# A change to a kernel

A Trainium2 kernel in raw Bass. Each change is traced through the code before it is run; then its result is given, and at the end why.

## The inputs

From the reference program:

~~~python
D_MODEL = 1024
BATCH = 1
SEQ = 512
DEPTH = 2
DEC_BATCH = 8
DEC_SEQ = 4
PAST_LEN = 4096
PAGE_SIZE = 128
D_FF = 2816
ML_HEADS = 4
ML_DK = 128
ML_DV = D_MODEL // ML_HEADS
GLA_HEADS = 4
GLA_DK = 128
GLA_DV = D_MODEL // GLA_HEADS
GLA_RANK = 16
GLA_TAU = 16.0
LRU_WIDTH = D_MODEL
LRU_BLOCKS = 8
LRU_BW = LRU_WIDTH // LRU_BLOCKS
LRU_C = 8.0
CONV_W = 4
CHUNK = 64
N_BRANCH = 3
EPS = 1e-6
ML_QK = ML_HEADS * ML_DK
GLA_QK = GLA_HEADS * GLA_DK
SPLITS = (ML_QK, ML_QK, D_MODEL, D_MODEL, 2 * ML_HEADS, GLA_QK, GLA_QK, D_MODEL, D_MODEL, GLA_RANK, LRU_WIDTH, LRU_WIDTH, N_BRANCH * D_MODEL)
D_IN = ML_QK * 2 + D_MODEL * 2 + 2 * ML_HEADS + GLA_QK * 2 + D_MODEL * 2 + GLA_RANK + LRU_WIDTH * 2 + N_BRANCH * D_MODEL
kernel_name = 'hybrid_mlstm_gla_rglru_macaron_step'
F32 = jnp.float32
~~~

The reference program's inputs, by name, type and shape:

~~~text
x_prompt: float32 [1, 512, 1024]
x_sample: float32 [8, 4, 1024]
state_mlstm_C: float32 [2, 8, 4, 256, 128]
state_mlstm_n: float32 [2, 8, 4, 128]
state_mlstm_m: float32 [2, 8, 4]
state_gla_S: float32 [2, 8, 4, 128, 256]
state_lru_h: float32 [2, 8, 1024]
state_lru_conv: float32 [2, 8, 3, 1024]
norm_ffn1: float32 [2, 1024]
w_ffn1_in: float32 [2, 1024, 5632]
w_ffn1_out: float32 [2, 2816, 1024]
norm_mix: float32 [2, 1024]
w_in: float32 [2, 1024, 11288]
b_ml_if: float32 [2, 8]
g_ml_norm: float32 [2, 1024]
w_gla_lr2: float32 [2, 16, 512]
b_gla_gate: float32 [2, 512]
g_gla_norm: float32 [2, 1024]
w_conv: float32 [2, 4, 1024]
b_conv: float32 [2, 1024]
w_lru_a: float32 [2, 8, 128, 128]
b_lru_a: float32 [2, 1024]
w_lru_i: float32 [2, 8, 128, 128]
b_lru_i: float32 [2, 1024]
lru_lambda: float32 [2, 1024]
w_out: float32 [2, 1024, 1024]
norm_ffn2: float32 [2, 1024]
w_ffn2_in: float32 [2, 1024, 5632]
w_ffn2_out: float32 [2, 2816, 1024]
norm_final: float32 [1024]
~~~

## The kernel

This version passes the check below. Parts that the changes do not touch are left out, as marked.

~~~python
from contextlib import ExitStack
import concourse.bass as bass
from concourse import mybir
F32 = mybir.dt.float32
F32R = mybir.dt.float32r
I32 = mybir.dt.int32
ALU = mybir.AluOpType
ACT = mybir.ActivationFunctionType
ds = bass.ds
P = 128
D = 1024
KT = D // P
DEPTH = 2
T = 512
SEQS, TS = 8, 4
NS = SEQS * TS
N = T + NS
HALF = N // 2
FF = 2816
HEADS = 4
DK = 128
DV = D // HEADS
C = 128
NC = T // C
EPS = 1e-6
NEG = -1e30
LEVELS = [64, 32, 16, 8, 4, 2, 1]
NL = len(LEVELS)
NLS = 2
FF_HALVES = [12, 10]
assert sum(FF_HALVES) * P == FF
W_SLOT = 2048
FFN_BLOCKS = sum(FF_HALVES) + 2 * KT
FFN_TILES = 2 * sum(FF_HALVES) + 2 * KT
HEAD_BLOCKS, HEAD_TILES = 4, 8
LRU_BLOCKS, LRU_TILES = 3, 6
MIX_BLOCKS = 2 * HEADS * HEAD_BLOCKS + KT // 2 * LRU_BLOCKS
GATE_TILES = 2
MIX_TILES = GATE_TILES + 2 * HEADS * HEAD_TILES + KT // 2 * LRU_TILES
OUT_BLOCKS, OUT_TILES = KT // 2, KT
BLK_MIX = FFN_BLOCKS
BLK_OUT = BLK_MIX + MIX_BLOCKS
BLK_FFN2 = BLK_OUT + OUT_BLOCKS
LAYER_BLOCKS = BLK_FFN2 + FFN_BLOCKS
TILE_MIX = FFN_TILES
TILE_OUT = TILE_MIX + MIX_TILES
TILE_FFN2 = TILE_OUT + OUT_TILES
LAYER_TILES = TILE_FFN2 + FFN_TILES
V_MIX, V_FFN2, V_NEXT, V_GML, V_GGLA = 0, 8, 16, 24, 32
V_CONV, V_BCONV, V_BA, V_BI, V_LAM, V_BGLA = 40, 72, 80, 88, 96, 104
V_COLS = 108
V_FIRST = DEPTH * V_COLS
V_ALL = V_FIRST + KT
GATE_W = KT * P
STORES = 2 + HEADS * 3 + HEADS * 2 + 4
def spread(ap, dim, n):
    shape = list(ap.shape)
    shape[dim] = n
    return ap.broadcast_to(shape)
class Chain:
    def __init__(self, eng, sem, ready):
        self.eng, self.sem, self.ready, self.n = eng, sem, ready, 0
        self.spare = eng.alloc_register(f"{sem.name}_spare")
        eng.reg_mov(self.spare, 1)
    def hold(self):
        self.eng.reg_alu(self.spare, self.spare, 1, ALU.max)
    def end(self):
        self.eng.wait_ge(self.ready, self.spare)
    def restart(self):
        self.hold()
        self.eng.sem_clear(self.sem)
        self.n = 0
    def link(self, ins):
        self.n += 1
        ins.then_inc(self.sem, 1)
        self.eng.wait_ge(self.sem, self.n)
CONST_LOADS = 9
def trunk(nc, x_T, w_up1, w_down1, w_mix, w_gates, w_o, w_up2, w_down2, vec, b_if, w_lr2, w_ra, w_ri, consts, level_masks,
          m0, c0, n0, s0, h0, conv0, o_y, o_pc, o_pm, o_ps, o_ph, o_pconv,
          o_sc, o_sn, o_sm, o_ss, o_sh, o_sconv, rows_dram):
    with ExitStack() as ctx:
        def sb(name, shape, dt=F32, where=ctx):
            return where.enter_context(nc.sbuf_tensor(name, shape, dt))
        def sem(name):
            return ctx.enter_context(nc.semaphore(name))
# ... lines 86 to 89 left out
        wh = sb("wh", [P, 2, W_SLOT], F32R)
        wl = sb("wl", [P, 2, W_SLOT], F32R)
        gstage = sb("gstage", [P, GATE_W])
        V = sb("vectors", [P, V_ALL])
        ones = sb("ones", [P, P])
# ... lines 95 to 100 left out
        xg = sb("xg", [P, N])
# ... lines 102 to 130 left out
        val = sb("val", [P, NC + 1, DV + P], where=heads)
        seven = sb("seven", [P, NL, N], where=heads)
        wS = sb("wS", [P, N], where=heads)
        Kw = sb("Kw", [P, NC, P], where=heads)
        Kts = sb("Kts", [NS, P], where=heads)
        Kws = sb("Kws", [NS, SEQS, P], where=heads)
        Cst = sb("Cst", [P, NC, DV + P], where=heads)
        CS = sb("CS", [P, SEQS, DV], where=heads)
        nS = sb("nS", [P, 2, SEQS], where=heads)
        qn = sb("qn", [P, NS], where=heads)
        hsq = sb("hsq", [P, 2, N], where=heads)
        Hh = sb("Hh", [P, 2, N], where=heads)
# ... lines 143 to 145 left out
        lr2 = sb("lr2", [P, P], where=heads)
# ... lines 147 to 166 left out
        def psum(name, shape):
            return ctx.enter_context(nc.psum_tensor(name, shape, F32))
        pair = [psum("stream_a", [P, 2, 512]), psum("stream_b", [P, 2, 512])]
        Q = psum("mix", [P, 4, 512])
# ... lines 171 to 193 left out
        root_done = sem("root_done")
        head_samples = sem("head_samples")
# ... lines 196 to 201 left out
        a_cs = sem("a_state_loaded")
        a_si, a_exin, a_ex = sem("a_si"), sem("a_exp_in"), sem("a_exp")
        a_scores, a_kw, a_u, a_c = sem("a_scores"), sem("a_weights"), sem("a_update"), sem("a_state")
# ... lines 205 to 207 left out
        b_lr, b_cs = sem("b_lr_loaded"), sem("b_state_loaded")
        b_z, b_zin, b_ln, b_diff, b_exp = sem("b_z"), sem("b_z_in"), sem("b_ln"), sem("b_diff"), sem("b_exp")
        b_fac, b_ring, b_took = sem("b_factors"), sem("b_ring_full"), sem("b_ring_took")
        b_u, b_c, b_out, b_h = sem("b_update"), sem("b_state"), sem("b_out"), sem("b_h")
        b_us, b_sq, b_sqs, b_var = sem("b_sample_update"), sem("b_squares"), sem("b_square_sum"), sem("b_var")
# ... lines 213 to 220 left out
        RB, SI, EM, Ex = seven[:, 0:4, :], seven[:, 4, :], seven[:, 5, :], seven[:, 6, :]
        glr = xg[64:80, :]
        kh, bc, eb = sq, acc, sd
        rr, aa = sd, (sq, xg)
        def halves(ap):
            return ap.rearrange("p (a b) -> p a b", a=2)
        def banks(p):
            return p[:, :, 0:HALF]
        block = ctx.enter_context(nc.Block())
        @block.sync
        def _(sp):
            sp.dma_start(V[:], vec).then_inc(vec_loaded, 16)
            def load(n, slot, src):
                sp.wait_ge(split_done, n + 1)
                width = src.shape[1]
                sp.dma_start(stage[:, slot, 0:width], src).then_inc(block_loaded[slot], 16)
            def ffn(L, first, w_up, w_down, gates=False):
                n = L * LAYER_BLOCKS + first
                up = down = 0
# ... lines 240 to 268 left out
        def _(pool):
            pool.memset(eps_t[:], EPS)
            pool.memset(zero_t[:], 0.0)
            pool.memset(one_t[:], 1.0).then_inc(split_done, 2)
            pool.memset(rstdT[:], 1.0).then_inc(tile_done, 2)
            pool.memset(sdT[:], 1.0).then_inc(init_done, 1)
        @block.tensor
        def _(pe):
            def three_pass(out, lhs, rhs, first, last):
                (lh, ll), (rh, rl) = lhs, rhs
                for a, b, f, z in ((lh, rh, first, False), (ll, rh, False, False), (lh, rl, False, last)):
                    mm = [pe.matmul(out(h), a(h), b(h), start=f, stop=z) for h in range(2)]
                return mm[-1]
            def block_ready(n):
                pe.wait_ge(split_done, n + 3)
            def tile(t, slot, k_tiles, width, col, act=(xh, xl), weights=(wh, wl), late=None, fresh=None,
                     count=1, ks=None):
                p = pair[slot]
                ks = ks or range(k_tiles)
                if ks[0] == 0:
                    pe.wait_ge(tile_free, t + 1)
                for k in ks:
                    if late and k >= k_tiles - 2:
                        late(k_tiles - 1 - k)
                    if fresh is not None:
                        pe.wait_ge(acc_ready, fresh - (k_tiles - 1 - k))
                    c0_ = k * width + col
                    mm = three_pass(lambda h: p[:, h, 0:HALF],
                                    [lambda h, w=w: w[:, c0_:c0_ + P] for w in weights],
                                    [lambda h, a=a: a[:, k, h * HALF:(h + 1) * HALF] for a in act],
                                    k == 0, k == k_tiles - 1)
                if ks[-1] == k_tiles - 1:
                    mm.then_inc(tile_done, count)
            def norm_squares():
                pe.wait_ge(const_loaded, 16 * CONST_LOADS)
                for h in range(2):
                    mm = pe.matmul(Q[:, h, 0:HALF], ones[:], acc[:, h * HALF:(h + 1) * HALF], start=True, stop=True)
                return mm
            def ffn_in_block(L, n, t, j, norm=None):
                block_ready(n)
                tile(t, 0, KT, 2 * P, 0, weights=(wh[:, j], wl[:, j]), fresh=norm)
                if norm is not None:
                    pe.wait_ge(acc_ready, norm)
                    norm_squares().then_inc(norm_sum, 1)
                tile(t + 1, 1, KT, 2 * P, P, weights=(wh[:, j], wl[:, j]))
            def ffn(L, first, first_tile, h_base, norm):
# ... lines 315 to 317 left out
                for half, tiles in enumerate(FF_HALVES):
# ... lines 319 to 327 left out
                    with pe.Fori(0, KT // 2) as i:
                        for j in range(2):
                            block_ready(i * 2 + (n + j))
                            tile(i * 2 + (t + j), j, tiles, P, 0, act=(hh, hl), weights=(wh[:, j], wl[:, j]),
                                 late=lambda left: pe.wait_ge(h_done, hd - left))
                    n, t = n + KT, t + KT
            def value_tiles(t, j):
                for which, starts in enumerate(([c * C for c in range(NC)], [N - C])):
                    pe.wait_ge(tile_free, t + which + 1)
                    for c, tok in enumerate(starts):
                        out = pair[which][:, c // 2, c % 2 * DV:(c % 2 + 1) * DV]
                        for k in range(KT):
                            for a, b, f, z in ((xh, wh, k == 0, False), (xl, wh, False, False),
                                               (xh, wl, False, k == KT - 1)):
                                mm = pe.matmul(out, a[:, k, tok:tok + C], b[:, j, k * DV:(k + 1) * DV],
                                               start=f, stop=z)
                    mm.then_inc(tile_done, 1)
            def pair_block(n, t, j, after_first=None):
                block_ready(n)
                tile(t, 0, KT, 2 * P, 0, weights=(wh[:, j], wl[:, j]))
                if after_first:
                    after_first()
                tile(t + 1, 1, KT, 2 * P, P, weights=(wh[:, j], wl[:, j]))
            def gate_block(L):
                pe.wait_ge(gate_split, L + 1)
                tile(L * LAYER_TILES + (TILE_MIX + 1), 1, KT, P, 0, weights=(gwh, gwl), count=GATE_TILES,
                     fresh=L * (3 * KT) + 2 * KT)
                pe.wait_ge(acc_ready, L * (3 * KT) + 2 * KT)
                norm_squares()
                for c in range(NC + 1):
                    tok = c * C if c < NC else N - C
                    mm = pe.matmul(Q[:, 2, c:c + 1], acc[:, tok:tok + C], ones[:, 0:1], start=True, stop=True)
                mm.then_inc(norm_sum, 1)
            def sample_states(b_, v, out_col, lhs_of):
                for s_ in range(SEQS):
                    mm = pe.matmul(Q[:, b_, out_col + s_ * TS:out_col + (s_ + 1) * TS], lhs_of(s_, v),
                                   qs[:, T + s_ * TS:T + (s_ + 1) * TS], start=False, stop=s_ == SEQS - 1,
                                   skip_group_check=True)
                return mm
            def sample_updates(pair_, b_, done):
                for e in range(2):
                    mm = pe.matmul(Q[:, b_, e * DV:(e + 1) * DV], Kws[:, 2 * pair_ + e, :], val[0:NS, NC, 0:DV],
                                   start=True, stop=True)
                mm.then_inc(done, 1)
            def column_sum(src, b_, done):
                for h in range(2):
                    mm = pe.matmul(Q[:, b_ + h, 0:HALF], ones[:], src[:, h * HALF:(h + 1) * HALF], start=True, stop=True)
                mm.then_inc(done, 1)
            def mlstm_head(L, i):
                B = L * HEADS + i
# ... lines 378 to 383 left out
                pe.wait_ge(tile_free, t + 4)
                pe.wait_ge(root_done, L * (2 * HEADS) + i + 1)
                pe.wait_ge(head_samples, taken)
                for c in range(NC):
                    sl = slice(c * C, (c + 1) * C)
# ... lines 389 to 396 left out
                for c in range(NC + 1):
                    m = C if c < NC else NS
                    mm = pe.matmul(Q[0:m, 2, 200 + c:201 + c], RB[0:1, 3, c * C:c * C + m], ones[0:1, 0:1],
                                   start=True, stop=True)
                mm.then_inc(a_scores, 1)
                def updates():
                    pe.wait_ge(a_kw, B + 1)
                    for c in range(NC):
                        pe.matmul(Q[:, c, 0:DV + P], Kw[:, c, :], val[:, c, :], start=True, stop=True).then_inc(a_u, 1)
                pair_block(n + 2, t + 4, 0, updates)
                def over_chunks(v):
                    vs = slice(v * P, (v + 1) * P)
                    for c in range(NC):
                        sl = slice(c * C, (c + 1) * C)
                        mm = pe.matmul(Q[:, v, sl], val[:, c, vs], wS[:, sl], start=True, stop=c == 0)
                        if c:
                            mm = pe.matmul(Q[:, v, sl], Cst[:, c - 1, vs], qs[:, sl], start=False, stop=True)
                    return mm
                pe.wait_ge(a_c, B * NC + NC)
                over_chunks(2)
                pe.wait_ge(a_cs, B * 32 + 32)
                for v in range(3):
                    pe.matmul(Q[:, 3, v * NS:(v + 1) * NS], val[0:NS, NC, v * P:(v + 1) * P], wS[0:NS, sm],
                              start=True, stop=False, skip_group_check=True)
                    if v < 2:
                        sample_states(3, v, v * NS, lambda s_, v_: CS[:, s_, v_ * P:(v_ + 1) * P])
                pe.matmul(Q[:, 3, 2 * NS:3 * NS], ones[:], qn[:], start=False, stop=True, skip_group_check=True)
                pe.matmul(Q[:, 3, 3 * NS:3 * NS + SEQS], Kts[:], Ex[0:NS, T + TS - 1:N:TS],
                          start=True, stop=True).then_inc(a_den, 1)
                over_chunks(0)
                over_chunks(1).then_inc(a_out, 1)
                def mean():
                    pe.wait_ge(a_h, B + 1)
                    column_sum(wS, 0, a_mean)
                    sample_updates(0, 2, a_us)
                    sample_updates(1, 3, a_us)
                pair_block(n + 3, t + 6, 1, mean)
                pe.wait_ge(a_sqs, B + 1)
                column_sum(hsq[:, 0], 0, a_var)
                for e in (2, 3):
                    pe.wait_ge(head_samples, taken + (e - 1))
                    sample_updates(e, e, a_us)
            def gla_head(L, i):
                B = L * HEADS + i
                n = L * LAYER_BLOCKS + i * HEAD_BLOCKS + (BLK_MIX + HEADS * HEAD_BLOCKS)
                t = L * LAYER_TILES + i * HEAD_TILES + (TILE_MIX + GATE_TILES + HEADS * HEAD_TILES)
                pe.wait_ge(b_lr, B * 16 + 16)
                pe.wait_ge(root_done, L * (2 * HEADS) + HEADS + 1 + i)
                for h in range(2):
                    mm = pe.matmul(Q[:, h, 0:HALF], lr2[64:80, :], xg[64:80, h * HALF:(h + 1) * HALF],
                                   start=True, stop=True)
                mm.then_inc(b_z, 1)
                pair_block(n, t, 0)
                block_ready(n + 1)
                value_tiles(t + 2, 1)
                sm = slice(T, N)
                def ring(r):
                    if r >= 4:
                        pe.wait_ge(b_took, B * 10 + (r - 3))
                    return r % 4
                def scores():
                    pe.wait_ge(b_fac, B + 1)
# ... lines 459 to 472 left out
                    pe.matmul(Q[0:NS, q, 0:NS], kT[:, sm], qT[:, sm], start=True, stop=True)
                    for e in range(NLS):
                        lv = seven[:, NL - NLS + e, sm]
                        mm = pe.matmul(Q[0:NS, q, (e + 1) * NS:(e + 2) * NS], lv, lv, start=True, stop=True)
                    mm.then_inc(b_ring, 1)
                pair_block(n + 2, t + 4, 0, scores)
                pe.wait_ge(b_took, B * 10 + 10)
                for c in range(NC):
                    pe.matmul(Q[:, c, 0:DV], Kw[:, c, :], val[:, c, 0:DV], start=True, stop=True).then_inc(b_u, 1)
                def outputs():
                    pe.wait_ge(b_c, B * NC + NC)
                    pe.wait_ge(b_cs, B * 16 + 16)
                    for v in range(2):
                        pe.matmul(Q[:, 2, v * NS:(v + 1) * NS], val[0:NS, NC, v * P:(v + 1) * P], wS[0:NS, sm],
                                  start=True, stop=False, skip_group_check=True)
                        sample_states(2, v, v * NS, lambda s_, v_: CS[:, s_, v_ * P:(v_ + 1) * P])
                    for v in range(2):
                        vs = slice(v * P, (v + 1) * P)
                        for c in range(NC):
                            sl = slice(c * C, (c + 1) * C)
                            mm = pe.matmul(Q[:, v, sl], val[:, c, vs], wS[:, sl], start=True, stop=c == 0)
                            if c:
                                mm = pe.matmul(Q[:, v, sl], Cst[:, c - 1, vs], qs[:, sl], start=False, stop=True)
                    mm.then_inc(b_out, 1)
                    sample_updates(0, 3, b_us)
                pair_block(n + 3, t + 6, 1, outputs)
                taken = L * (8 * HEADS) + i * 4 + (4 * HEADS + 1)
                pe.wait_ge(b_sqs, B + 1)
                sample_updates(1, 2, b_us)
                pe.wait_ge(head_samples, taken + 1)
                sample_updates(2, 3, b_us)
                column_sum(hsq[:, 0], 0, b_var)
                pe.wait_ge(head_samples, taken + 2)
                sample_updates(3, 2, b_us)
            def lru_pair(L, i, j2):
                pr = L * (KT // 2) + i * 2 + j2
                n = L * LAYER_BLOCKS + i * 6 + (BLK_MIX + 2 * HEADS * HEAD_BLOCKS + 3 * j2)
                t = L * LAYER_TILES + i * 12 + (TILE_MIX + GATE_TILES + 2 * HEADS * HEAD_TILES + 6 * j2)
                def gates(j):
                    if j2 == 0 and j == 0:
                        pe.wait_ge(l_w, L * 64 + i * 32 + 32)
                    pe.wait_ge(l_xc, pr * 2 + (j + 1))
                    pe.wait_ge(l_sig, pr * 2 + (j + 1))
                    for w_, b_ in ((wra, 0), (wri, 2)):
                        for h in range(2):
                            mm = pe.matmul(Q[:, b_ + h, 0:HALF], w_[:, 2 * j2 + j, :], xc[:, j, h * HALF:(h + 1) * HALF],
                                           start=True, stop=True)
                    mm.then_inc(l_ri, 1)
                s0_ = j2 % 2
                pair_block(n, t, s0_)
                pair_block(n + 1, t + 2, 1 - s0_, lambda: gates(0))
                gates(1)
                pair_block(n + 2, t + 4, s0_)
            with pe.Fori(0, DEPTH) as L:
# ... lines 527 to 535 left out
                with pe.Fori(0, OUT_BLOCKS // 2) as i:
                    for j in range(2):
# ... lines 538 to 540 left out
                        for ks in (range(KT - 2), range(KT - 2, KT)) if j == 0 else (range(KT),):
                            for e in range(2):
                                tile(t + e, e, KT, 2 * P, e * P, act=(mh, ml), weights=(wh[:, j], wl[:, j]), ks=ks,
                                     late=lambda left: pe.wait_ge(m_ready, L * KT + (KT - left)))
                ffn(L, BLK_FFN2, TILE_FFN2, sum(FF_HALVES), L * (3 * KT) + 3 * KT)
            pe.wait_ge(acc_ready, DEPTH * 3 * KT + KT)
            norm_squares().then_inc(norm_sum, 1)
        @block.scalar
        def _(act):
            chain = Chain(act, act_chain, init_done)
            act.wait_ge(init_done, 1)
            for h in range(2):
                if h:
                    act.wait_ge(vec_loaded, 16)
                ks = slice(h * (KT // 2), (h + 1) * (KT // 2))
                act.dma_start(x[:, ks, :], x_T[:, ks, :]).then_inc(x_loaded[h], 16)
            col = 0
            for dst in (ident, ones, neg_p, neg_s, seqm, reset):
# ... lines 559 to 563 left out
            act.dma_start(m0t[:], m0).then_inc(const_loaded, 16)
            def ln_1p_exp_neg_abs(dst, src, done):
                chain.link(act.activation(dst, src, ACT.Abs))
                chain.link(act.activation(dst, dst, ACT.Exp, scale=-1.0))
                act.activation(dst, dst, ACT.Ln, bias=one_t[0:dst.shape[0], :]).then_inc(done, 1)
            def split_hi(nh, slot, through, width):
                act.wait_ge(block_loaded[slot], nh * 16 + 16)
                act.wait_ge(tile_done, through + 3)
                act.activation(wh[:, slot, 0:width], stage[:, slot, 0:width], ACT.Copy).then_inc(hi_done, 1)
            def high_part(m, g_col):
                act.activation(xh[:, m, :], x[:, m, :], ACT.Copy, scale=V[:, ds(g_col, 1)]).then_inc(xh_ready, 1)
            act.wait_ge(vec_loaded, 16)
            for m in range(KT):
# ... lines 577 to 581 left out
                if m in (0, 3):
                    first = m // 3
                    act.wait_ge(block_loaded[first], 16)
                    act.activation(wh[:, first, :], stage[:, first, :], ACT.Copy).then_inc(hi_done, 1)
            act.wait_ge(const_loaded, 16 * CONST_LOADS)
            for l in range(DEPTH):
                ln_1p_exp_neg_abs(c8[:, l * KT:(l + 1) * KT],
                                  V[:, l * V_COLS + V_LAM:l * V_COLS + V_LAM + KT], c8_in)
            def norm_root(k, tokens_too=False):
                act.wait_ge(norm_sum, k + 1)
                if tokens_too:
                    act.activation(sdT[:], Q[:, 2, 0:NC + 1], ACT.Sqrt, bias=eps_t[:], scale=1.0 / D)
                act.activation(halves(sd[:]), banks(Q[:, 0:2]), ACT.Sqrt, bias=eps_t[:],
                               scale=1.0 / D).then_inc(sd_ready, 1)
            def tile_taken(t):
                act.wait_ge(tile_free, t + 3)
            def squares(t, m, g_col):
                tile_taken(t)
                high_part(m, g_col)
                act.activation(sq[:], x[:, m, :], ACT.Square).then_inc(sq_ready, 1)
            def ffn(L, first, first_tile, norm, g_col, gates=False, last=False):
                nh = L * (LAYER_BLOCKS // 2) + first // 2
                t = L * LAYER_TILES + first_tile
                norm_root(norm)
                for half, tiles in enumerate(FF_HALVES):
                    def up(i, width):
                        for j in range(2):
                            tj = i * 4 + (t + 2 * j)
                            tile_taken(tj)
                            act.activation(sg[:], gs[:], ACT.Silu).then_inc(silu_done, 1)
                            split_hi(i + (nh + 1), j, tj + 1, width)
# ... lines 613 to 620 left out
                    def down(i, width):
                        for j in range(2):
                            if half == 1:
                                squares(i * 2 + (t + j), i * 2 + j, g_col + i * 2 + j)
                            if width:
                                split_hi(i + (nh + 1), j, i * 2 + (t + j), width)
# ... lines 627 to 630 left out
            def gate_tiles(t):
                for v in range(2):
                    tile_taken(t + v)
                    act.activation(Gm[:, v, :], tg[:], ACT.Sigmoid).then_inc(gate_act, 1)
                for v in range(2):
                    yield
                    tile_taken(t + 2 + v)
                    act.activation(tg[:], tg[:], ACT.Sigmoid).then_inc(gate_act, 1)
            def head_root():
                act.activation(halves(hsq[:, 1, :]), banks(Q[:, 0:2]), ACT.Sqrt, bias=eps_t[:],
                               scale=1.0 / DV).then_inc(root_done, 1)
            def mlstm_head(L, i):
                B = L * HEADS + i
# ... lines 644 to 651 left out
                act.wait_ge(state_stored, stored)
                act.dma_start(CS[:], c0[L, i]).then_inc(a_cs, 16)
                act.dma_start(nS[:, 0, :], n0[L, i]).then_inc(a_cs, 16)
                split_hi(nh + 1, 0, t + 1, 2 * D)
                split_hi(nh + 1, 1, t + 3, 2 * D)
                act.wait_ge(a_exin, B + 1)
                for c in range(NC):
                    sl = slice(c * C, (c + 1) * C)
                    act.activation(Ex[:, sl], Ex[:, sl], ACT.Exp, bias=cols[:, c:c + 1])
                act.activation(Ex[0:NS, T:N], Ex[0:NS, T:N], ACT.Exp, bias=cols[0:NS, NC:NC + 1]).then_inc(a_ex, 1)
                gates = gate_tiles(t + 4)
                next(gates)
# ... lines 664 to 676 left out
            def gla_head(L, i, last=False):
                B = L * HEADS + i
# ... lines 679 to 710 left out
            def lru_pair(L, i, j2):
                pr = L * (KT // 2) + i * 2 + j2
                nh = L * (LAYER_BLOCKS // 2) + i * LRU_BLOCKS + (BLK_MIX + 2 * HEADS * HEAD_BLOCKS) // 2
                t = L * LAYER_TILES + i * 12 + (TILE_MIX + GATE_TILES + 2 * HEADS * HEAD_TILES + 6 * j2)
                def gates(j):
                    k = pr * 2 + j
                    g = L * V_COLS + i * 4 + (2 * j2 + j)
                    act.wait_ge(l_ri, k + 1)
                    act.activation(halves(rr[:]), banks(Q[:, 0:2]), ACT.Sigmoid, bias=V[:, ds(g + V_BA, 1)])
                    act.activation(halves(ii[:, j]), banks(Q[:, 2:4]), ACT.Sigmoid,
                                   bias=V[:, ds(g + V_BI, 1)]).then_inc(l_sig, 1)
                    act.wait_ge(l_sig, k + 2)
                    c = L * KT + i * 4 + (2 * j2 + j)
                    act.activation(aa[j][:], rr[:], ACT.Exp, scale=c8[:, ds(c, 1)])
                    act.activation(tt[:, j], rr[:], ACT.Tanh, scale=nc8[:, ds(c, 1)]).then_inc(l_at, 1)
                    act.wait_ge(l_min, k + 1)
                    act.activation(tt[:, j], tt[:, j], ACT.Sqrt).then_inc(l_mult, 1)
                def gelu(v):
                    tile_taken(t + 2 + v)
                    act.activation(lyg[:, v, :], lyg[:, v, :], ACT.Gelu_apprx_tanh).then_inc(l_act, 1)
                def split(b):
                    split_hi(nh + (3 * j2 + b) // 2, (3 * j2 + b) % 2, t + 2 * b - 3, 2 * D)
                split(2)
                gates(0)
                gelu(0)
                split(3)
                gates(1)
                gelu(1)
                for v in range(2):
                    tile_taken(t + 4 + v)
                    act.activation(tt[:, v], tt[:, v], ACT.Sigmoid).then_inc(l_act, 1)
                split(4)
# ... lines 743 to 783 left out
        def _(dve):
# ... lines 785 to 788 left out
            def tile_ready(t):
                dve.wait_ge(tile_done, t + 3)
            def take(t, slot, dst, scale=None):
                tile_ready(t)
                if scale is None:
                    ins = tt_(halves(dst), banks(pair[slot]), rs2, ALU.mult)
                else:
                    ins = stt(halves(dst), banks(pair[slot]), scale, rs2, ALU.mult, ALU.mult)
                ins.then_inc(tile_free, 1)
                dve.wait_ge(tile_free, t + 3)
            def split_lo(n, slot, width):
                dve.wait_ge(hi_done, n + 1)
                tt_(wl[:, slot, 0:width], stage[:, slot, 0:width], wh[:, slot, 0:width].bitcast(F32),
                    ALU.subtract).then_inc(split_done, 1)
            def prepare(m, g_col, n_sq):
                dve.wait_ge(xh_ready, n_sq + 1)
                stt(xl[:, m, :], x[:, m, :], V[:, ds(g_col, 1)], xh[:, m, :].bitcast(F32), ALU.mult, ALU.subtract)
                dve.wait_ge(sq_ready, n_sq + 1)
                tt_(acc[:], acc[:], sq[:], ALU.add).then_inc(acc_ready, 1)
                dve.wait_ge(acc_ready, n_sq + 1)
            def residual(t, slot, m, scale):
                tile_ready(t)
                stt(halves(x[:, m, :]), banks(pair[slot]), scale, halves(x[:, m, :]),
                    ALU.mult, ALU.add).then_inc(tile_free, 1)
                dve.wait_ge(tile_free, t + 3)
            def clear_acc():
                chain.restart()
                link(dve.memset(acc[:], 0.0))
            def reciprocal_norm(k):
                dve.wait_ge(sd_ready, k + 1)
                chain.restart()
                link(dve.reciprocal(rstd[:], sd[:]))
# ... lines 821 to 848 left out
                    def down(i, width):
                        chain.restart()
                        for j in range(2):
                            residual(i * 2 + (t + j), j, i * 2 + j, 0.5)
                            if half == 1:
                                prepare(i * 2 + j, g_col + i * 2 + j, norm * KT + i * 2 + (KT + j))
                            if width:
                                split_lo(i * 2 + (n + 2 + j), j, width)
# ... lines 857 to 884 left out
            def gate_rows(L):
                R = [merged[0:HEADS, r, :] for r in range(KT)]
# ... lines 887 to 891 left out
                link(ts_(R[4], R[4], bif[:, ds(L, 1), 0], None, ALU.add))
                ts_(R[5], R[5], bif[:, ds(L, 1), 1], None, ALU.add).then_inc(gate_in, 1)
                dve.wait_ge(gate_ln, L + 1)
                link(stt(R[7], R[5], 0.0, R[6], ALU.min, ALU.subtract))
# ... lines 896 to 917 left out
            def take_values(t):
                take_prompt_values(t)
                take_sample_values(t + 1)
            def take_prompt_values(t):
                tile_ready(t)
                tt_(val[:, 0:NC, 0:DV], pair[0][:].rearrange("p a (b v) -> p (a b) v", b=2),
                    spread(rstdT[:, 0:NC].unsqueeze(2), 2, DV), ALU.mult).then_inc(tile_free, 1)
                dve.wait_ge(tile_free, t + 3)
            def take_sample_values(t):
                tile_ready(t)
                ts_(val[0:NS, NC, 0:DV], pair[1][C - NS:C, 0, 0:DV], rstdT[C - NS:C, NC:NC + 1], None,
                    ALU.mult).then_inc(tile_free, 1)
                dve.wait_ge(tile_free, t + 3)
            def take_gate(L, i, t, slot, v, acts, kind, g_col, between=None):
                take(t, slot, tg[:])
                if between:
                    between()
                dve.wait_ge(gate_act, acts + 1)
                if kind == "silu":
                    link(tt_(Gm[:, v, :], Gm[:, v, :], tg[:], ALU.mult))
                if kind == "branch":
                    link(stt(Gm[:, v, :], Gm[:, v, :], V[:, ds(g_col, 1)], tg[:], ALU.mult, ALU.mult))
            def states(c_, width, dec, b_of, up, done, base):
                dve.wait_ge(up, base + (c_ + 1))
                src = Q[:, b_of(c_), 0:width]
                if c_ == 0:
                    ins = dve.tensor_copy(Cst[:, 0, 0:width], src)
                else:
                    ins = stt(Cst[:, c_, 0:width], Cst[:, c_ - 1, 0:width], dec(c_), src, ALU.mult, ALU.add)
                ins.then_inc(done, 1)
                dve.wait_ge(done, base + (c_ + 1))
            def sample_states(decay, pair_, b_, updated, B, number):
                dve.wait_ge(updated, B * 4 + (pair_ + 1))
                for e in range(2):
                    s_ = 2 * pair_ + e
                    k = T + s_ * TS + TS - 1
                    ins = stt(CS[:, s_, :], CS[:, s_, :], decay[:, k:k + 1], Q[:, b_, e * DV:(e + 1) * DV],
                              ALU.mult, ALU.add)
                ins.then_inc(head_samples, 1)
                dve.wait_ge(head_samples, number * 4 + (pair_ + 2))
            def square_sum(squared, k, done):
                dve.wait_ge(squared, k + 1)
                tt_(hsq[:, 0, :], hsq[:, 0, :], hsq[:, 1, :], ALU.add).then_inc(done, 1)
                dve.wait_ge(done, k + 1)
            def merge_head(i, first, number, done=None):
                dve.wait_ge(root_done, number + 2)
                link(dve.reciprocal(hsq[:, 1, :], hsq[:, 1, :]))
                r = spread(hsq[:, 1, :].unsqueeze(1), 1, 2)
# ... lines 966 to 968 left out
                else:
# ... lines 970 to 973 left out
                    else:
                        ins.then_inc(done, 1)
            def mlstm_head(L, i, first=False):
                B = L * HEADS + i
# ... lines 978 to 1008 left out
                tt_(Kws[:], spread(Kts[:].unsqueeze(1), 1, SEQS),
                    spread(Ex[0:NS, T + TS - 1:N:TS].unsqueeze(2), 2, P), ALU.mult).then_inc(a_kw, 1)
                dve.wait_ge(a_cs, B * 32 + 32)
                link(tt_(qn[:].rearrange("p (s t) -> p s t", t=TS), qs[:, T:N].rearrange("p (s t) -> p s t", t=TS),
                         spread(nS[:, 0, :].unsqueeze(2), 2, TS), ALU.mult))
                take_gate(L, i, t + 4, 0, 0, acts, "sigmoid", None)
                for c in range(NC):
                    states(c, DV + P, lambda c: SI[:, c * C + C - 1:(c + 1) * C], lambda c: c, a_u, a_c, B * NC)
                if not first:
                    merge_head(i - 1, True, number - 1)
                take_gate(L, i, t + 5, 1, 1, acts + 1, "sigmoid", None)
                split_lo(n + 4, 0, 2 * D)
                dve.wait_ge(a_den, B + 1)
                for sl, den in ((slice(0, T), Q[:, 2, :]), (slice(T, N), Q[:, 3, 2 * NS:3 * NS])):
                    link(stt(tg[:, sl], den, -1.0, EM[:, sl], ALU.mult, ALU.max))
                    link(tt_(tg[:, sl], tg[:, sl], den, ALU.max))
                link(dve.reciprocal(tg[:], tg[:]))
                link(tt_(nS[:, 1, :], nS[:, 0, :], SI[:, T + TS - 1:N:TS], ALU.mult))
                link(tt_(Hh[:, :, T:N], Q[:, 3, 0:2 * NS].rearrange("p (v t) -> p v t", v=2),
                         spread(tg[:, T:N].unsqueeze(1), 1, 2), ALU.mult))
                link(tt_(nS[:, 1, :], nS[:, 1, :], Q[:, 3, 3 * NS:3 * NS + SEQS], ALU.add))
                dve.wait_ge(a_out, B + 1)
                link(tt_(Hh[:, :, 0:T], Q[:, 0:2, :], spread(tg[:, 0:T].unsqueeze(1), 1, 2), ALU.mult))
                tt_(wS[:], Hh[:, 0, :], Hh[:, 1, :], ALU.add).then_inc(a_h, 1)
                take_gate(L, i, t + 6, 0, 0, acts + 2, "branch", gcol)
                dve.wait_ge(a_mean, B + 1)
                for v in range(2):
                    ins = stt(halves(Hh[:, v, :]), banks(Q[:, 0:2]), -1.0 / DV, halves(Hh[:, v, :]), ALU.mult, ALU.add)
                ins.then_inc(a_hc, 1)
                sample_states(SI, 0, 2, a_us, B, number)
# ... lines 1039 to 1045 left out
            def gla_head(L, i, first=False):
                B = L * HEADS + i
# ... lines 1048 to 1052 left out
                chain.restart()
                dve.wait_ge(b_z, B + 1)
                z, l_, la = seven[:, 0, :], seven[:, 1, :], seven[:, 2, :]
                ts_(halves(z), banks(Q[:, 0:2]), V[:, ds(L * V_COLS + i + V_BGLA, 1)], None,
                    ALU.add).then_inc(b_zin, 1)
                take(t, 0, qT[:], DK ** -0.5)
                dve.wait_ge(b_ln, B + 1)
# ... lines 1060 to 1093 left out
                def ring(r):
                    dve.wait_ge(b_ring, B * 10 + (r + 1))
                def level(r):
                    ring(r)
                    av = wS[:, 0:T].rearrange("p (c t) -> p c t", c=NC)
                    src = Q[:, r % 4, :].rearrange("p (c t) -> p c t", c=NC)
                    if r == 0:
                        ins = tt_(av, src, spread(ident[:].unsqueeze(1), 1, NC), ALU.mult)
                    else:
                        chain.hold()
                        ins = dve.copy_predicated(av, spread(masks[:, r - 1, :].unsqueeze(1), 1, NC), src)
                    ins.then_inc(b_took, 1)
                    dve.wait_ge(b_took, B * 10 + (r + 1))
# ... lines 1107 to 1116 left out
                    spread(seqm[:].unsqueeze(2), 2, P), ALU.mult).then_inc(b_took, 1)
                take_gate(L, i, t + 5, 1, 1, acts + 1, "silu", None)
                split_lo(n + 4, 0, 2 * D)
                for c in range(NC):
                    states(c, DV, lambda c_: eb[:, c_ * C + C - 1:(c_ + 1) * C], lambda c_: c_, b_u, b_c, B * NC)
                merge_head(HEADS - 1 if first else i - 1, first, number - 1)
                take_gate(L, i, t + 6, 0, 0, acts + 2, "branch", gcol)
                dve.wait_ge(b_out, B + 1)
                dve.tensor_copy(Hh[:, :, 0:T], Q[:, 0:2, :])
                dve.tensor_copy(Hh[:, :, T:N], Q[:, 2, 0:2 * NS].rearrange("p (v t) -> p v t", v=2)).then_inc(b_h, 1)
                sample_states(eb, 0, 3, b_us, B, number)
                square_sum(b_sq, B, b_sqs)
                take_gate(L, i, t + 7, 1, 1, acts + 3, "branch", gcol + 1,
                          between=lambda: (sample_states(eb, 1, 2, b_us, B, number),
                                           sample_states(eb, 2, 3, b_us, B, number)))
                split_lo(n + 5, 1, 2 * D)
                sample_states(eb, 3, 2, b_us, B, number)
                link(tt_(Hh[:], Hh[:], Gm[:], ALU.mult))
            def lru_pair(L, i, j2):
                pr = L * (KT // 2) + i * 2 + j2
                n = L * LAYER_BLOCKS + i * (2 * LRU_BLOCKS) + (BLK_MIX + 2 * HEADS * HEAD_BLOCKS + LRU_BLOCKS * j2)
                t = L * LAYER_TILES + i * 12 + (TILE_MIX + GATE_TILES + 2 * HEADS * HEAD_TILES + 6 * j2)
                chain.restart()
                def at(j):
                    return i * 4 + (2 * j2 + j)
                def take_x(j):
                    tile_ready(t + j)
                    tt_(lxp[:, j, 3:3 + HALF], pair[j][:, 0, 0:HALF], rstd[:, 0:HALF], ALU.mult)
                    tt_(lxp[:, j, 3 + HALF:3 + T], pair[j][:, 1, 0:T - HALF], rstd[:, HALF:T], ALU.mult)
                    tt_(lxs[:, j, :, 3:3 + TS],
                        pair[j][:, 1, T - HALF:HALF].rearrange("p (s t) -> p s t", t=TS),
                        rstd[:, T:N].rearrange("p (s t) -> p s t", t=TS), ALU.mult).then_inc(tile_free, 1)
                    dve.wait_ge(tile_free, t + (j + 3))
                    dve.wait_ge(l_vec, L * 32 + 32)
                    link(dve.tensor_copy(lxs[:, j, :, 0:3], cv0[:, at(j), :, :]))
# ... lines 1152 to 1166 left out
                def recur(j):
                    k = pr * 2 + j
                    dve.wait_ge(l_at, k + 1)
                    link(tt_(hseq[:, j, :], aa[j][:], aa[j][:], ALU.mult))
                    stt(tt[:, j], hseq[:, j, :], 1.0, tt[:, j], ALU.add, ALU.mult).then_inc(l_min, 1)
                    link(tt_(ii[:, j], ii[:, j], xc[:, j, :], ALU.mult))
                    dve.wait_ge(l_mult, k + 1)
# ... lines 1174 to 1182 left out
                def take_y(v):
                    take(t + 2 + v, v, lyg[:, v, :])
                def split(b):
                    split_lo(n + b, (3 * j2 + b) % 2, 2 * D)
# ... lines 1187 to 1259 left out
    def up(w):
        w = w.reshape(DEPTH, KT, P, 2, FF // P, P)
        return w.transpose(0, 4, 2, 1, 3, 5).reshape(DEPTH, FF // P, P, 2 * D)
    def down(w):
        w = w.reshape(DEPTH, FF // P, P, KT, P).transpose(0, 3, 2, 1, 4)
        b = np.zeros((DEPTH, 2 * KT, P, FF_HALVES[0] * P), f)
        first = 0
        for h, n in enumerate(FF_HALVES):
            b[:, h * KT:(h + 1) * KT, :, 0:n * P] = w[:, :, :, first:first + n].reshape(DEPTH, KT, P, n * P)
            first += n
        return b
    def blocks(w):
        n = w.shape[2] // (2 * P)
        return w.reshape(DEPTH, KT, P, n, 2 * P).transpose(0, 3, 2, 1, 4).reshape(DEPTH, n, P, 2 * D)
# ... lines 1274 to 1291 left out
    def feat(v):
        return v.reshape(DEPTH, -1, P).transpose(0, 2, 1)
# ... lines 1294 to 1323 left out
_OUTS = {
# ... lines 1325 to 1329 left out
def kernel(**inputs):
# ... lines 1331 to 1336 left out
    for name, v in _layout(inputs).items():
        arrays[f"in_{name}"] = v
        args[name] = nc.dram_tensor(f"in_{name}", v.shape, mb.dt.from_np(v.dtype), kind="ExternalInput").ap()
    for name, shape in _OUTS.items():
        args[name] = nc.dram_tensor(f"out_{name}", shape, mb.dt.float32, kind="ExternalOutput").ap()
    args["rows_dram"] = nc.dram_tensor("rows_scratch", (HEADS, 4 * N), mb.dt.float32, kind="Internal").ap()
# ... lines 1343 to 1358 left out
~~~

## The check

Each version is built for the chip and then run in the instruction-level simulator with its race detector on. The run must end, and the outputs must be finite and agree with the reference within bounds. A version can fail by a data race, a semaphore race, a deadlock, NaN or inf, wrong values, a read of memory that it has not written, or a refusal by the build. The simulator fills memory that was never written with NaN and refuses most reads of bytes that still belong to an earlier tile.

## Change 1, to the kernel above

~~~diff
--- before.py
+++ after.py
@@ -26,6 +26,7 @@
 NEG = -1e30
 LEVELS = [64, 32, 16, 8, 4, 2, 1]
 NL = len(LEVELS)
+SM = DV + P
 NLS = 2
 FF_HALVES = [12, 10]
 assert sum(FF_HALVES) * P == FF
@@ -342,12 +343,17 @@
                                 mm = pe.matmul(out, a[:, k, tok:tok + C], b[:, j, k * DV:(k + 1) * DV],
                                                start=f, stop=z)
                     mm.then_inc(tile_done, 1)
-            def pair_block(n, t, j, after_first=None):
+            def pair_block(n, t, j, after_first=None, inside=((), ())):
                 block_ready(n)
-                tile(t, 0, KT, 2 * P, 0, weights=(wh[:, j], wl[:, j]))
-                if after_first:
-                    after_first()
-                tile(t + 1, 1, KT, 2 * P, P, weights=(wh[:, j], wl[:, j]))
+                for e in range(2):
+                    done = 0
+                    for k, between in inside[e]:
+                        tile(t + e, e, KT, 2 * P, e * P, weights=(wh[:, j], wl[:, j]), ks=range(done, k))
+                        between()
+                        done = k
+                    tile(t + e, e, KT, 2 * P, e * P, weights=(wh[:, j], wl[:, j]), ks=range(done, KT))
+                    if after_first and e == 0:
+                        after_first()
             def gate_block(L):
                 pe.wait_ge(gate_split, L + 1)
                 tile(L * LAYER_TILES + (TILE_MIX + 1), 1, KT, P, 0, weights=(gwh, gwl), count=GATE_TILES,
@@ -403,7 +409,15 @@
                     pe.wait_ge(a_kw, B + 1)
                     for c in range(NC):
                         pe.matmul(Q[:, c, 0:DV + P], Kw[:, c, :], val[:, c, :], start=True, stop=True).then_inc(a_u, 1)
-                pair_block(n + 2, t + 4, 0, updates)
+                def sample_out(v):
+                    if v == 0:
+                        pe.wait_ge(a_cs, B * 32 + 32)
+                    pe.matmul(Q[:, 3, SM + v * NS:SM + (v + 1) * NS], val[0:NS, NC, v * P:(v + 1) * P],
+                              wS[0:NS, sm], start=True, stop=False, skip_group_check=True)
+                    if v < 2:
+                        sample_states(3, v, SM + v * NS, lambda s_, v_: CS[:, s_, v_ * P:(v_ + 1) * P])
+                pair_block(n + 2, t + 4, 0, updates,
+                           ((), ((KT // 2, lambda: sample_out(0)), (KT - 1, lambda: sample_out(1)))))
                 def over_chunks(v):
                     vs = slice(v * P, (v + 1) * P)
                     for c in range(NC):
@@ -414,14 +428,10 @@
                     return mm
                 pe.wait_ge(a_c, B * NC + NC)
                 over_chunks(2)
-                pe.wait_ge(a_cs, B * 32 + 32)
-                for v in range(3):
-                    pe.matmul(Q[:, 3, v * NS:(v + 1) * NS], val[0:NS, NC, v * P:(v + 1) * P], wS[0:NS, sm],
-                              start=True, stop=False, skip_group_check=True)
-                    if v < 2:
-                        sample_states(3, v, v * NS, lambda s_, v_: CS[:, s_, v_ * P:(v_ + 1) * P])
-                pe.matmul(Q[:, 3, 2 * NS:3 * NS], ones[:], qn[:], start=False, stop=True, skip_group_check=True)
-                pe.matmul(Q[:, 3, 3 * NS:3 * NS + SEQS], Kts[:], Ex[0:NS, T + TS - 1:N:TS],
+                sample_out(2)
+                pe.matmul(Q[:, 3, SM + 2 * NS:SM + 3 * NS], ones[:], qn[:], start=False, stop=True,
+                          skip_group_check=True)
+                pe.matmul(Q[:, 3, SM + 3 * NS:SM + 3 * NS + SEQS], Kts[:], Ex[0:NS, T + TS - 1:N:TS],
                           start=True, stop=True).then_inc(a_den, 1)
                 over_chunks(0)
                 over_chunks(1).then_inc(a_out, 1)
@@ -440,13 +450,14 @@
                 B = L * HEADS + i
                 n = L * LAYER_BLOCKS + i * HEAD_BLOCKS + (BLK_MIX + HEADS * HEAD_BLOCKS)
                 t = L * LAYER_TILES + i * HEAD_TILES + (TILE_MIX + GATE_TILES + HEADS * HEAD_TILES)
-                pe.wait_ge(b_lr, B * 16 + 16)
-                pe.wait_ge(root_done, L * (2 * HEADS) + HEADS + 1 + i)
-                for h in range(2):
-                    mm = pe.matmul(Q[:, h, 0:HALF], lr2[64:80, :], xg[64:80, h * HALF:(h + 1) * HALF],
-                                   start=True, stop=True)
-                mm.then_inc(b_z, 1)
-                pair_block(n, t, 0)
+                def decays():
+                    pe.wait_ge(b_lr, B * 16 + 16)
+                    pe.wait_ge(root_done, L * (2 * HEADS) + HEADS + 1 + i)
+                    for h in range(2):
+                        mm = pe.matmul(Q[:, h, 0:HALF], lr2[64:80, :], xg[64:80, h * HALF:(h + 1) * HALF],
+                                       start=True, stop=True)
+                    mm.then_inc(b_z, 1)
+                pair_block(n, t, 0, inside=(((3, decays),), ()))
                 block_ready(n + 1)
                 value_tiles(t + 2, 1)
                 sm = slice(T, N)
@@ -479,13 +490,14 @@
                 pe.wait_ge(b_took, B * 10 + 10)
                 for c in range(NC):
                     pe.matmul(Q[:, c, 0:DV], Kw[:, c, :], val[:, c, 0:DV], start=True, stop=True).then_inc(b_u, 1)
+                def sample_out(v):
+                    if v == 0:
+                        pe.wait_ge(b_cs, B * 16 + 16)
+                    pe.matmul(Q[:, 3, SM + v * NS:SM + (v + 1) * NS], val[0:NS, NC, v * P:(v + 1) * P],
+                              wS[0:NS, sm], start=True, stop=False, skip_group_check=True)
+                    sample_states(3, v, SM + v * NS, lambda s_, v_: CS[:, s_, v_ * P:(v_ + 1) * P])
                 def outputs():
                     pe.wait_ge(b_c, B * NC + NC)
-                    pe.wait_ge(b_cs, B * 16 + 16)
-                    for v in range(2):
-                        pe.matmul(Q[:, 2, v * NS:(v + 1) * NS], val[0:NS, NC, v * P:(v + 1) * P], wS[0:NS, sm],
-                                  start=True, stop=False, skip_group_check=True)
-                        sample_states(2, v, v * NS, lambda s_, v_: CS[:, s_, v_ * P:(v_ + 1) * P])
                     for v in range(2):
                         vs = slice(v * P, (v + 1) * P)
                         for c in range(NC):
@@ -494,16 +506,20 @@
                             if c:
                                 mm = pe.matmul(Q[:, v, sl], Cst[:, c - 1, vs], qs[:, sl], start=False, stop=True)
                     mm.then_inc(b_out, 1)
-                    sample_updates(0, 3, b_us)
-                pair_block(n + 3, t + 6, 1, outputs)
+                    sample_updates(0, 2, b_us)
                 taken = L * (8 * HEADS) + i * 4 + (4 * HEADS + 1)
+                def second():
+                    pe.wait_ge(b_h, B + 1)
+                    sample_updates(1, 3, b_us)
+                def third():
+                    pe.wait_ge(head_samples, taken + 1)
+                    sample_updates(2, 2, b_us)
+                pair_block(n + 3, t + 6, 1, outputs,
+                           (((3, lambda: sample_out(0)), (6, lambda: sample_out(1))), ((4, second), (7, third))))
                 pe.wait_ge(b_sqs, B + 1)
-                sample_updates(1, 2, b_us)
-                pe.wait_ge(head_samples, taken + 1)
-                sample_updates(2, 3, b_us)
                 column_sum(hsq[:, 0], 0, b_var)
                 pe.wait_ge(head_samples, taken + 2)
-                sample_updates(3, 2, b_us)
+                sample_updates(3, 3, b_us)
             def lru_pair(L, i, j2):
                 pr = L * (KT // 2) + i * 2 + j2
                 n = L * LAYER_BLOCKS + i * 6 + (BLK_MIX + 2 * HEADS * HEAD_BLOCKS + 3 * j2)
@@ -1019,14 +1035,14 @@
                 take_gate(L, i, t + 5, 1, 1, acts + 1, "sigmoid", None)
                 split_lo(n + 4, 0, 2 * D)
                 dve.wait_ge(a_den, B + 1)
-                for sl, den in ((slice(0, T), Q[:, 2, :]), (slice(T, N), Q[:, 3, 2 * NS:3 * NS])):
+                for sl, den in ((slice(0, T), Q[:, 2, :]), (slice(T, N), Q[:, 3, SM + 2 * NS:SM + 3 * NS])):
                     link(stt(tg[:, sl], den, -1.0, EM[:, sl], ALU.mult, ALU.max))
                     link(tt_(tg[:, sl], tg[:, sl], den, ALU.max))
                 link(dve.reciprocal(tg[:], tg[:]))
                 link(tt_(nS[:, 1, :], nS[:, 0, :], SI[:, T + TS - 1:N:TS], ALU.mult))
-                link(tt_(Hh[:, :, T:N], Q[:, 3, 0:2 * NS].rearrange("p (v t) -> p v t", v=2),
+                link(tt_(Hh[:, :, T:N], Q[:, 3, SM:SM + 2 * NS].rearrange("p (v t) -> p v t", v=2),
                          spread(tg[:, T:N].unsqueeze(1), 1, 2), ALU.mult))
-                link(tt_(nS[:, 1, :], nS[:, 1, :], Q[:, 3, 3 * NS:3 * NS + SEQS], ALU.add))
+                link(tt_(nS[:, 1, :], nS[:, 1, :], Q[:, 3, SM + 3 * NS:SM + 3 * NS + SEQS], ALU.add))
                 dve.wait_ge(a_out, B + 1)
                 link(tt_(Hh[:, :, 0:T], Q[:, 0:2, :], spread(tg[:, 0:T].unsqueeze(1), 1, 2), ALU.mult))
                 tt_(wS[:], Hh[:, 0, :], Hh[:, 1, :], ALU.add).then_inc(a_h, 1)
@@ -1123,14 +1139,14 @@
                 take_gate(L, i, t + 6, 0, 0, acts + 2, "branch", gcol)
                 dve.wait_ge(b_out, B + 1)
                 dve.tensor_copy(Hh[:, :, 0:T], Q[:, 0:2, :])
-                dve.tensor_copy(Hh[:, :, T:N], Q[:, 2, 0:2 * NS].rearrange("p (v t) -> p v t", v=2)).then_inc(b_h, 1)
-                sample_states(eb, 0, 3, b_us, B, number)
+                dve.tensor_copy(Hh[:, :, T:N], Q[:, 3, SM:SM + 2 * NS].rearrange("p (v t) -> p v t", v=2)).then_inc(b_h, 1)
+                sample_states(eb, 0, 2, b_us, B, number)
                 square_sum(b_sq, B, b_sqs)
+                sample_states(eb, 1, 3, b_us, B, number)
                 take_gate(L, i, t + 7, 1, 1, acts + 3, "branch", gcol + 1,
-                          between=lambda: (sample_states(eb, 1, 2, b_us, B, number),
-                                           sample_states(eb, 2, 3, b_us, B, number)))
+                          between=lambda: sample_states(eb, 2, 2, b_us, B, number))
                 split_lo(n + 5, 1, 2 * D)
-                sample_states(eb, 3, 2, b_us, B, number)
+                sample_states(eb, 3, 3, b_us, B, number)
                 link(tt_(Hh[:], Hh[:], Gm[:], ALU.mult))
             def lru_pair(L, i, j2):
                 pr = L * (KT // 2) + i * 2 + j2
~~~

### Trace

1. Hunks in order.
- `SM = DV + P` = 384, a column offset in PSUM bank 3 of `Q`.
- `pair_block` gains `inside`, which splits a tile's k loop and runs callbacks between the pieces; it touches `pair[e]`, `tile_free`, `tile_done`.
- PE mLSTM: `sample_out(0)` and `sample_out(1)` move into tile `t+5` at k=4 and k=7. They write `Q[:,3,384:448]`, and the `a_cs` wait moves with them.
- PE mLSTM: `sample_out(2)`, the `qn` matmul and the `Kts` matmul shift by `SM` and stay after the `a_c` wait.
- PE GLA: `decays` (waits `b_lr`, `root_done`; writes banks 0, 1; increments `b_z`) moves into tile `t` at k=3.
- PE GLA: the sample outputs move from bank 2 to bank 3 at `SM`, into tile `t+6` at k=3 and k=6, ahead of the `b_c` wait. The update banks become 2, 3, 2, 3, with `second` and `third` inside tile `t+7`.
- DVE mLSTM and DVE GLA: reads shift by `SM`, banks are swapped, and `sample_states(eb, 1, 3)` moves before `take(t+7)`.

2. Split tiles. For `inside[1] = ((4,..),(7,..))` the ranges are 0..3, 4..6 and 7. `ks[0] == 0` waits on `tile_free` once, and `ks[-1] == k_tiles - 1` increments `tile_done` once. `start` is set at k=0 only. The interleaved matmuls go to `Q`, not `pair`, so the open group keeps its written-bits. No range is empty.

3. Columns. mLSTM uses 384:416, 416:448, 448:480 and 480:488, all below 512. The state update for chunk 3 occupies `Q[:,3,0:384]`, so the bytes are disjoint. GLA's chunk 3 uses 0:256. Each `start=True` clears the bits of bank 3 only after the previous sample group is finished, and the update groups are single matmuls, so accumulation holds.

4. mLSTM, bank 3, head B=0. Is the moved PE write ordered against the DVE read of the same bank?
- PE order: tile `t+4`; `updates` (wait `a_kw >= 1`, four matmuls, `a_u` 1..4); tile `t+5` k=0..3; `pe.wait_ge(a_cs, 32)`; `sample_out(0)` writes bank 3; k=4..6; `sample_out(1)` writes bank 3; k=7; `pe.wait_ge(a_c, 4)`.
- DVE order: increments `a_kw`; `take_gate(t+4)`; `states(c)` for c=0..3. At c=3 it waits `a_u >= 4` and reads `src = Q[:, 3, 0:384]` on 128 partitions, then increments `a_c` to 4.
- In the earlier version the sample writes stood after `pe.wait_ge(a_c, B * NC + NC)`, so the read was complete first. Two of them now stand before that wait.
- Can anything else order the read before the write? Between `updates` and `sample_out(0)` the PE waits on `tile_free >= t+6` and on `a_cs`. With the offset of 2 seen in `dve.wait_ge(tile_free, t + 3)`, the value `t+6` is reached by the take of tile `t+3`, which precedes `states`. `a_cs` is a DMA semaphore. Neither wait follows `a_c`.
- Can the write be ordered before the read? The DVE waits only for `a_u >= 4`, which a matmul issued before `sample_out(0)` increments.
- The two accesses are therefore unordered. The output `Q[:,3,384:416]` spans 128 partitions (`lhsT` has 128 columns), so all four quadrants overlap with the read.
- The Trainium skill, page "PSUM — Partial Sum Buffer", states that a TensorE write and a VectorE read in one bank and quadrant collide even at disjoint columns, and that PSUM is to be guarded by bank, not by address. This is a bank conflict in the very first head, and it repeats for B=1..7.

5. Inputs of the moved mLSTM reads. `CS` is covered by `a_cs >= B*32+32` (32 at B=0, 256 at B=7). `val[0:NS, NC]` is written by `take_sample_values(t+3)` and covered by `tile_free`. The writers of `wS` and `qs` in `mlstm_head` are left out and are not judged.

6. `qn`. The DVE writes `qn` before `states`, and the PE reads it after the `a_c` wait. The wait on `a_cs` has left that spot but now occurs earlier on the same queue. `sample_out(2)` follows `a_c`, which closes its bank 3 write.

7. GLA, bank 3, B=0. The same question arises.
- PE order: wait `b_took >= 10`; four updates (`b_u` 1..4, chunk 3 into `Q[:,3,0:256]`); tile `t+6` k=0..2; `b_cs >= 16`; `sample_out(0)` into bank 3; `sample_out(1)` at k=6; then `outputs` with `pe.wait_ge(b_c, 4)`.
- DVE order: `take_gate(t+5)`, `split_lo(n+4)`, `states(0..3)`, the last of which reads bank 3.
- PE waits in between: `block_ready(n+3)` needs `split_done >= n+6`. `split_lo(m)` brings it to `m+3`, so this is the split of block `n+3`, before `states`. `tile_free >= t+7` is the take of `t+4`, also earlier.
- Nothing orders these writes with the read either, which makes a second bank conflict, met after the mLSTM heads.

8. GLA update ring.
- `sample_updates(0, 2)` follows `b_c`, so the states read of bank 2 is done.
- `second` waits `b_h >= B+1`, which the copy out of `Q[:,3,384:448]` increments, before it overwrites `Q[:,3,0:512]`.
- `third` waits `head_samples >= taken+1`. For L=0, i=0, `taken` = 17. The definition of `number` is left out. The printed PE wait `root_done >= HEADS+1+i` = 5 does not fix it, and the unchanged pairing (pair 0 done gives `taken+1`) is kept: pair 0 now reads bank 2, which `third` rewrites.
- `taken+2` covers pair 1 in bank 3 for the last update.
- A remaining overlap: `sample_updates(0, 2)` runs beside the DVE copies of banks 0, 1 and 3, which are different banks.

9. Deadlock in tile `t+7`. `second` needs `b_h`. The DVE reaches it after `take_gate(t+6)` and `b_out`, both produced by the PE earlier. `third` needs `sample_states(eb,0,2)`, which waits `b_us >= 1`, issued in `outputs`. The DVE then runs `square_sum`, then pair 1 (`b_us >= 2` from `second`), then `take(t+7)`. The PE finishes k=7 after `third`. `between` needs `b_us >= 3`, given by `third`. `b_sqs` arrives before the PE asks for it. The printed lines contain no cycle.

10. `decays` at k=3 of tile `t`. Its waits move with it. `root_done` comes from the previous head's root, which depends on `b_var` or `a_var`, issued earlier. The DVE waits for `b_z` before `take(t)`, and the PE gives `b_z` before `tile_done`, so the order is compatible. Banks 0 and 1 remain guarded by `root_done`.

11. Forecast. The bytes, counts and accumulation groups hold, and no cycle appears. The first fault is the mLSTM `sample_out(0)` write to bank 3 against the `states(3)` read, unordered on every schedule once it left the `a_c` wait. The GLA twin in step 7 comes second. The byte ranges are disjoint, so the result turns on a bank-level report. The version is expected to fail as a PSUM bank conflict.

Verdict before the run: it fails with a data race (chance of passing: 14 in 100).

### Result

The version failed with a data race.

~~~text
PsumBankConflict: PSUM bank conflict (core 0): PE WRITE(mix) and the earlier DVE READ(mix) both use PSUM bank 7, partitions 0-31, and nothing orders them: the earlier instruction is DVE instruction #264 and engine PE is only synchronized with DVE instructions through #258.
Prior Instruction I-7513 : DVE TensorScalarPtr wait:S[a_update]>=4 out=[dt.float32@Cst_set+1152:[[1536, 128], [1, 384]]] in=[dt.float32@Cst_set+768:[[1536, 128], [1, 384]], dt.float32@seven_set+2687:[[3808, 128], [1, 1]], dt.float32@mix_set+1536:[[2048, 128], [1, 384]]] op0=AluOpType.mult reverse0=False op1=AluOpType.add reverse1=False apply_transpose=False is_tensor_scalar_addr=False is_scalar_tensor_tensor=True is_tensor_tensor_scan=False negate_second_output=False  update:S[a_state]++1
Current Instruction I-2058 :  PE Matmult wait:S[a_state_loaded]>=R[PE_tmp_2055] out=[dt.float32@mix_set+1920:[[2048, 128], [1, 32]]] in=[dt.float32@wS_set+512:[[544, 32], [1, 32]], dt.float32@val_set+1536:[[1920, 32], [1, 128]]] start_tensor_calc=True stop_tensor_calc=False tile_size=(32, 128) tile_position=(0, 0) 
~~~

## Trying a fix

Step 4 found this fault: I-2058 is `sample_out(0)` writing bank 3 of `Q` at column 384 (offset 1920, reported bank 7), and I-7513 is the unordered `states(3)` read. Step 7 names the GLA twin. Each `sample_out(0)` needs the state wait first.

~~~diff
--- before.py
+++ after.py
@@ -412,4 +412,5 @@
                 def sample_out(v):
                     if v == 0:
+                        pe.wait_ge(a_c, B * NC + NC)
                         pe.wait_ge(a_cs, B * 32 + 32)
                     pe.matmul(Q[:, 3, SM + v * NS:SM + (v + 1) * NS], val[0:NS, NC, v * P:(v + 1) * P],
@@ -493,4 +494,5 @@
                 def sample_out(v):
                     if v == 0:
+                        pe.wait_ge(b_c, B * NC + NC)
                         pe.wait_ge(b_cs, B * 16 + 16)
                     pe.matmul(Q[:, 3, SM + v * NS:SM + (v + 1) * NS], val[0:NS, NC, v * P:(v + 1) * P],
~~~

Both bank 3 writes now follow the fourth `states` read, while staying inside their tiles. The new risk is deadlock: the PE holds tile `t+5` or `t+6` open during the wait. The printed DVE code reaches `states` before taking either tile, so no cycle shows, although the GLA ScalarE lines are left out. A fault in the moved `decays` or the swapped update banks could still have been hidden. Chance of passing: 86 in 100.

The patched version passed the check.

The run confirms that the version with both waits ends cleanly in the simulator; it was not run on a chip. The patch cures the fault and keeps the matmuls inside their tiles. It gives up their overlap with the four `states` steps. The later `a_c` and `b_c` waits now repeat an earlier one. The GLA wait was not tested alone. The forecast leaves the ScalarE lines open as left out; the pass shows no deadlock there.

## Why change 1 failed

The deciding rule comes from the message and from the Trainium skill, page "PSUM — Partial Sum Buffer": guard by bank and quadrant, not by address. Before the change, `pe.wait_ge(a_c, B * NC + NC)` stood ahead of these matmuls, and `b_c` did the same in the GLA head.

A chip is harmed too when the accesses overlap in time: the page reports `PSUM_COLLISION`, status 1004 and mostly wrong reads (this kernel not run there).

The trace in hindsight. Step 4 decided it and holds. The result settles step 11: the check reports by bank despite disjoint columns. Step 7's GLA conflict was not reached in the failing run; the patched version adds the `b_c` wait there, so no run showed that conflict by itself. Three steps rested on left-out lines: step 8 on `number`, step 9 on the ScalarE lines that increment `b_sq`, step 10 on the wait before `head_root`. Step 9 also says that `b_sqs` arrives before the PE asks for it; no printed line orders that. `third` needs only pair 0, which the DVE takes before `square_sum`, so the PE may reach the wait first and stop there, and `pe.wait_ge(b_sqs, B + 1)` covers either order. The patched version keeps `second`, `third` and `decays` as the change placed them, and it passes in the simulator.

To carry over. When a matmul is moved earlier on the PE queue, list the waits it jumps over and check each PSUM bank and quadrant it writes against other engines' reads and writes. Shifting to free columns of the same bank and quadrant does not replace the semaphore.
